# Two transformer layers with cross-attention, then a sparse-attention and recurrent block

A Trainium2 kernel in raw Bass, and a series of changes to it. Each change is traced through the code, then its result is given.

Each engine has a `Queue` that collects its instructions, and every marked instruction returns a token of semaphore and count that later instructions wait on. `gemm` streams the weights in chunks: SP loads them into a ring of four `raw` buffers, ACT and DVE split each chunk into a high and a low part, and TensorE sums three products for each 128 rows of a chunk in one half of the eight PSUM banks. `take_half` switches halves for every column group, so `on_group` can empty one half while the other is filled. Between chunks `gemm` pops closures from `urgent`, which issue head scaling and transposes of the previous group. Norms and head statistics share the two `xn` buffers guarded by `xn_free`, and the mixers place their tensors in areas from `base` that `handover()` separates.

## The inputs

The reference program's inputs, by name, type and shape:

~~~text
x: float32 [1, 512, 1024]
mem: float32 [1, 256, 1024]
ffn1_norm: float32 [2, 1024]
ffn1_w_gu: float32 [2, 1024, 5632]
ffn1_w_down: float32 [2, 2816, 1024]
mix_norm: float32 [2, 1024]
ev_w_in: float32 [1, 1024, 2304]
ev_q_gain: float32 [1, 64]
ev_k_gain: float32 [1, 64]
ev_sinks: float32 [1, 8]
ev_w_out: float32 [1, 1024, 1024]
od_w_in: float32 [1, 1024, 3072]
od_q_gain: float32 [1, 64]
od_k_gain: float32 [1, 64]
od_w_out: float32 [1, 1024, 1024]
xa_norm: float32 [2, 1024]
xa_mem_norm: float32 [2, 1024]
xa_w_q: float32 [2, 1024, 1024]
xa_w_kv: float32 [2, 1024, 2048]
xa_q_gain: float32 [2, 256]
xa_k_gain: float32 [2, 256]
xa_w_o: float32 [2, 1024, 1024]
ffn2_norm: float32 [2, 1024]
ffn2_w_gu: float32 [2, 1024, 5632]
ffn2_w_down: float32 [2, 2816, 1024]
norm_mix_pre_2: float32 [1, 1024]
w_in_2: float32 [1, 1024, 6216]
conv_w_2: float32 [1, 4, 1024]
conv_b_2: float32 [1, 1024]
rg_w_a_2: float32 [1, 16, 64, 64]
rg_b_a_2: float32 [1, 1024]
rg_w_x_2: float32 [1, 16, 64, 64]
rg_b_x_2: float32 [1, 1024]
rg_lambda_2: float32 [1, 1024]
idx_k_ln_g_2: float32 [1, 64]
idx_k_ln_b_2: float32 [1, 64]
w_rnn_out_2: float32 [1, 1024, 1024]
w_att_out_2: float32 [1, 1024, 1024]
w_o_2: float32 [1, 1024, 1024]
norm_mix_post_2: float32 [1, 1024]
norm_ffn_pre_2: float32 [1, 1024]
w_ffn_gate_2: float32 [1, 1024, 2816]
w_ffn_up_2: float32 [1, 1024, 2816]
w_ffn_down_2: float32 [1, 2816, 1024]
norm_ffn_post_2: float32 [1, 1024]
~~~

## The kernel

This version passes the check below. Parts that the changes do not touch are left out, as marked.

~~~python
from contextlib import ExitStack
import numpy as np
import concourse.bass as bass
from concourse import mybir
F32 = mybir.dt.float32
F32R = mybir.dt.float32r
ALU = mybir.AluOpType
AF = mybir.ActivationFunctionType
AX = mybir.AxisListType.X
P = 128
S = 512
NT = S // P
D = 1024
KD = D // P
FF = 2816
KF = FF // P
MEM = 256
EPS = 1e-6
NEG = -1.0e30
FLOOR = -3.0e38
TAKEN = -3.3e38
NRAW = 4
NW = 4
AHEAD = 3
class Sem:
    def __init__(self, handle):
        self.handle = handle
        self.count = 0
class Queue:
    def __init__(self, sem):
        self.sem = sem
        self.items = []
        self.met = {}
    def wait(self, *tokens):
        for t in tokens:
            if t is None:
                continue
            if isinstance(t, list):
                self.wait(*t)
                continue
            sem, value = t
            if self.met.get(sem, 0) < value:
                self.met[sem] = value
                self.items.append(lambda e, h=sem.handle, v=value: e.wait_ge(h, v))
    def do(self, fn, *tokens, mark=True):
        self.wait(*tokens)
        if not mark:
            self.items.append(fn)
            return None
        self.sem.count += 1
        self.items.append(lambda e, h=self.sem.handle: fn(e).then_inc(h, 1))
        return (self.sem, self.sem.count)
    def dma(self, out, in_, sem, *tokens):
        self.wait(*tokens)
        sem.count += 16
        self.items.append(lambda e, h=sem.handle: e.dma_start(out, in_).then_inc(h, 16))
        return (sem, sem.count)
    def now(self):
        return (self.sem, self.sem.count) if self.sem.count else None
    def play(self, engine):
        for item in self.items:
            item(engine)
class Bank:
    def __init__(self, ap):
        self.ap = ap
        self.free = []
class Area:
    def __init__(self, at):
        self.at = at
    def take(self, nc, name, shape, dt):
        n = 4 * int(np.prod(shape[1:]))
        t = nc.alloc_sbuf_tensor_at(name, shape, dt, offset=self.at)
        self.at += -(-n // 32) * 32
        return t
    def sub(self, skip=0):
        return Area(self.at + skip)
class Act:
    def __init__(self, hi, lo, n):
        self.hi, self.lo, self.n = hi, lo, n
        self.tok = {}
        self.free = []
def params_layout():
    names = []
    for l in range(2):
        names += [(f"ffn1_norm{l}", 8), (f"mix_norm{l}", 8), (f"xa_norm{l}", 8), (f"xa_mem_norm{l}", 8),
                  (f"ffn2_norm{l}", 8), (f"xa_q_gain{l}", 2), (f"xa_k_gain{l}", 2)]
    names += [("ev_q_gain", 1), ("ev_k_gain", 1), ("od_q_gain", 1), ("od_k_gain", 1), ("ev_sinks", 8),
              ("norm_mix_pre", 8), ("norm_ffn_pre", 8), ("conv_b", 8), ("rg_b_a", 8), ("rg_b_x", 8),
              ("rg_lambda", 8), ("conv_w", 32)]
    at, off = {}, 0
    for n, w in names:
        at[n] = (off, w)
        off += w
    return at, off
PRM, NPRM = params_layout()
MISC = {"ident": (0, 128), "strict": (128, 128), "causal": (256, 128), "cos": (384, 32), "sin": (416, 32)}
NMISC = 448
def program(nc, T, out, stop=None):
    ctx = ExitStack()
    def sb(name, shape, dt=F32, area=None):
        if area is None:
            return ctx.enter_context(nc.sbuf_tensor(name, shape, dt))
        return area.take(nc, name, shape, dt)
    def sem(name):
        return Sem(ctx.enter_context(nc.semaphore(name)))
    pe, act, dve, pool, sp = (Queue(sem("s_" + n)) for n in ("pe", "act", "dve", "pool", "sp"))
    s_st = sem("s_st")
    s_cst = sem("s_cst")
    banks = [Bank(ctx.enter_context(nc.psum_tensor(f"ps{i}", [P, 512], F32))) for i in range(8)]
    x = sb("x", [P, NT, D])
    hTh = sb("hTh", [P, KD, S], F32R)
    hTl = sb("hTl", [P, KD, S], F32R)
    hT = Act(hTh, hTl, S)
    raw = [sb(f"raw{i}", [P, 2, 512]) for i in range(NRAW)]
    wh = [sb(f"wh{i}", [P, 2, 512], F32R) for i in range(NW)]
    wl = [sb(f"wl{i}", [P, 2, 512], F32R) for i in range(NW)]
    s_raw = [sem(f"s_raw{i}") for i in range(NRAW)]
    xn = [sb(f"xn{i}", [P, D]) for i in range(2)]
    xn_free = [[], []]
    prm = sb("prm", [P, NPRM])
    misc = sb("misc", [P, NMISC])
    half = sb("half", [P, 64])
    stat = sb("stat", [P, 16])
    ident = misc[:, 0:128]
    base = -(-nc.sbuf_base // 64) * 64
    def par(name):
        o, w = PRM[name]
        return prm[:, o:o + w]
    def mis(name):
        o, w = MISC[name]
        return misc[:, o:o + w]
    t_cst = [sp.dma(prm[:, :], T["prm"], s_cst), sp.dma(misc[:, :], T["misc"], s_cst)][-1]
    s_x = [sem(f"s_x{t}") for t in range(NT)]
    xtok = [[sp.dma(x[:, t, :], T["x"][0, t * P:(t + 1) * P, :], s_x[t])] for t in range(NT)]
    t_half = pool.do(lambda e: e.memset(half[:, :], -0.5))
    def gate_up(name, wg, wu, a="h"):
        return (name, KD, [[(wg, c, 256, a, "A"), (wu, c, 256, a, "A")] for c in range(0, FF, 256)])
    def rows(name, w, K, widths, a="h", form="B", c0=0):
        groups = []
        for n in widths:
            groups.append([(w, c0, n, a, form)])
            c0 += n
        return (name, K, groups)
    GEMMS = []
    for l in range(2):
        wgu, wd = T["ffn1_w_gu"][l], T["ffn1_w_down"][l]
        GEMMS.append(gate_up(f"f1u{l}", wgu[:, 0:FF], wgu[:, FF:2 * FF]))
        GEMMS.append(rows(f"f1d{l}", wd, KF, [512, 512], "f"))
        if l == 0:
            w = T["ev_w_in"][0]
            GEMMS.append((f"in{l}", KD, [[(w, 0, 512, "h", "B")], [(w, 512, 256, "h", "B")], [(w, 1792, 512, "h", "B")],
                                         [(w, 768, 512, "h", "A")], [(w, 1280, 512, "h", "A")]]))
            GEMMS.append(rows(f"out{l}", T["ev_w_out"][0], KD, [512, 512]))
        else:
            w = T["od_w_in"][0]
            GEMMS.append(rows(f"in{l}", w, KD, [512] * 6))
            GEMMS.append(rows(f"out{l}", T["od_w_out"][0], KD, [512, 512]))
        GEMMS.append(rows(f"kv{l}", T["xa_w_kv"][l], KD, [512] * 4, "m"))
        GEMMS.append(rows(f"xq{l}", T["xa_w_q"][l], KD, [512] * 2))
        GEMMS.append(rows(f"xo{l}", T["xa_w_o"][l], KD, [512] * 2))
        wgu, wd = T["ffn2_w_gu"][l], T["ffn2_w_down"][l]
        GEMMS.append(gate_up(f"f2u{l}", wgu[:, 0:FF], wgu[:, FF:2 * FF]))
        GEMMS.append(rows(f"f2d{l}", wd, KF, [512, 512], "f"))
    w = T["w_in_2"][0]
    GEMMS.append(("idx", KD, [[(w, 3584, 512, "h", "B")], [(w, 4096, 72, "h", "B")]]))
    GEMMS.append(rows("qkv", w, KD, [512] * 3, c0=2048))
    GEMMS.append(("rnn", KD, [[(w, c, 256, "h", "A"), (w, 1024 + c, 256, "h", "A")] for c in range(0, 1024, 256)]))
    GEMMS.append(("ya", KD, [[seg] for c in range(0, 1024, 512)
                             for seg in ((w, 4168 + c, 512, "h", "A"), (T["w_rnn_out_2"][0], c, 512, "y", "A"))]))
    GEMMS.append(rows("gb", w, KD, [512] * 2, form="A", c0=5192))
    GEMMS.append(rows("yb", T["w_att_out_2"][0], KD, [512] * 2, form="A"))
    GEMMS.append(rows("wo", T["w_o_2"][0], KD, [512] * 2, "y"))
    GEMMS.append(gate_up("f3u", T["w_ffn_gate_2"][0], T["w_ffn_up_2"][0]))
    GEMMS.append(rows("f3d", T["w_ffn_down_2"][0], KF, [512, 512], "f"))
    stream = [(segs, kp) for _, K, groups in GEMMS for segs in groups for kp in range(K // 2)]
    first = {}
    n = 0
    for name, K, groups in GEMMS:
        first[name] = n
        n += len(groups) * K // 2
    spec = {g[0]: g for g in GEMMS}
    t_raw, t_hi, t_lo, t_used = {}, {}, {}, {}
    done = {"load": 0, "split": 0}
    def load(n):
        if n >= len(stream):
            return
        segs, kp = stream[n]
        r = n % NRAW
        old = n - NRAW
        o = 0
        for w, c, width, _, _ in segs:
            t_raw[n] = sp.dma(raw[r][:, :, o:o + width],
                              w[kp * 256:(kp + 1) * 256, c:c + width].rearrange("(c p) n -> p c n", p=P),
                              s_raw[r], t_hi.get(old), t_lo.get(old))
            o += width
    def split(n):
        if n >= len(stream):
            return
        W = sum(s[2] for s in stream[n][0])
        r, i = n % NRAW, n % NW
        src, hi, lo = raw[r][:, :, 0:W], wh[i][:, :, 0:W], wl[i][:, :, 0:W]
        t_hi[n] = act.do(lambda e: e.activation(hi, src, AF.Copy), t_raw[n], t_used.get(n - NW))
        t_lo[n] = dve.do(lambda e: e.tensor_tensor(lo, src, hi.bitcast(F32), ALU.subtract),
                         t_raw[n], t_hi[n], t_used.get(n - NW))
    def advance(n):
        while done["split"] <= n + AHEAD:
            while done["load"] < done["split"] + NRAW:
                load(done["load"])
                done["load"] += 1
            split(done["split"])
            done["split"] += 1
# ... lines 212 to 215 left out
    def flush():
        while later:
            later.pop(0)()
    def drain():
        while urgent:
            urgent.pop(0)()
        flush()
    def take_half():
        side[0] ^= 1
        return banks[4 * side[0]:4 * side[0] + 4]
    def gemm(name, acts, on_group, background_per_chunk=0):
        _, K, groups = spec[name]
        n = first[name]
        for g, segs in enumerate(groups):
            bk = take_half()
            jobs, o, b = [], 0, 0
            for _, _, width, a, form in segs:
                A = acts[a]
                if form == "A":
                    for j in range(width // P):
                        jobs.append((bk[b], A, "A", slice(o + j * P, o + (j + 1) * P), slice(0, A.n)))
                        b += 1
                else:
                    for t in range(A.n // P):
                        jobs.append((bk[b], A, "B", slice(o, o + width), slice(t * P, (t + 1) * P)))
                        b += 1
                o += width
            toks = []
            blocks = [[kp] for kp in range(K // 2)]
            if g == len(groups) - 1:
                blocks[-2:] = [[K // 2 - 2, K // 2 - 1]]
            for block in blocks:
                advance(n)
                for u in range(len(block)):
                    pe.wait(t_hi[n + u], t_lo[n + u])
                ks = [(2 * kp + kk, n + kp - block[0], kk) for kp in block for kk in range(2)]
                order = [(k, job) for k in ks for job in jobs] if len(block) == 1 else \
                        [(k, job) for job in jobs for k in ks]
                for (k, m, kk), (bank, A, form, wc, tc) in order:
                    i = m % NW
                    pe.wait(A.tok[k])
                    if k == 0:
                        pe.wait(bank.free)
                    Wh, Wl = wh[i][:, kk, wc], wl[i][:, kk, wc]
                    Ah, Al = A.hi[:, k, tc], A.lo[:, k, tc]
                    for q, (p0, p1) in enumerate(((Wh, Ah), (Wh, Al), (Wl, Ah)) if form == "A" else
                                                 ((Ah, Wh), (Ah, Wl), (Al, Wh))):
                        M = (wc.stop - wc.start) if form == "B" else A.n
                        end = k == K - 1 and q == 2
                        t = pe.do(lambda e, o_=bank.ap[:, 0:M], l_=p0, r_=p1, s_=(k == 0 and q == 0), e_=end:
                                  e.matmul(o_, l_, r_, start=s_, stop=e_),
                                  mark=end or (q == 2 and kk == 1 and bank is jobs[-1][0]))
                        if end:
                            toks.append(t)
                    t_used[m] = t
                for _ in block:
                    if urgent:
                        urgent.pop(0)()
                    for _ in range(background_per_chunk):
                        if background:
                            background.pop(0)()
                n += len(block)
            for job in jobs:
                job[1].free = [t_used[n - 1]]
            flush()
            on_group(g, [j[0] for j in jobs], toks)
    def rstd(src, dst, scale, *tokens):
        t = pool.do(lambda e: e.tensor_scalar(dst, src, scale, EPS, ALU.mult, ALU.add), *tokens)
        w = dst.shape[1]
        return pool.do(lambda e: e.tensor_tensor(dst, dst, half[:, 0:w], ALU.pow), t, t_half)
    def halves(src, A, k, cols, tokens, scale=None):
        hi, lo = A.hi[:, k, cols], A.lo[:, k, cols]
        if scale is None:
            t = act.do(lambda e: e.activation(hi, src, AF.Copy), tokens, A.free)
            t2 = dve.do(lambda e: e.tensor_tensor(lo, src, hi.bitcast(F32), ALU.subtract), t, tokens, A.free)
        else:
            t = act.do(lambda e: e.activation(hi, src, AF.Copy, scale=scale), tokens, A.free)
            t2 = dve.do(lambda e: e.scalar_tensor_tensor(lo, src, scale, hi.bitcast(F32), ALU.mult, ALU.subtract),
                        t, tokens, A.free)
        A.tok[k] = [t, t2]
        return t2
    def norm(src, toks, gain, A):
        nt = A.n // P
        last = {}
        for t in range(nt):
            b = t % 2
            buf = xn[b]
            t1 = act.do(lambda e, t=t, buf=buf: e.activation(buf[:, :], src[:, t, :], AF.Square,
                                                             accum_out=stat[:, t:t + 1]), toks[t], xn_free[b],
                        stat_free)
            t2 = rstd(stat[:, t:t + 1], stat[:, 8 + t:9 + t], 1.0 / D, t1, stat_free)
            t3 = dve.do(lambda e, t=t, buf=buf: e.tensor_scalar(buf[:, :], src[:, t, :], stat[:, 8 + t:9 + t], None,
                                                                ALU.mult), t1, t2, toks[t])
            for c in range(KD):
                if t == 0:
                    pe.wait(banks[c].free)
                last[c] = pe.do(lambda e, c=c, t=t, buf=buf: e.transpose(banks[c].ap[:, t * P:(t + 1) * P],
                                                                         buf[:, c * P:(c + 1) * P], ident),
                                t3, t_cst, mark=t == nt - 1 or c == KD - 1)
            xn_free[b] = [last[KD - 1]]
        stat_free[:] = [t3]
        for c in range(KD):
            banks[c].free = [halves(banks[c].ap[:, 0:A.n], A, c, slice(0, A.n), last[c], gain[:, c:c + 1])]
    stat_free = []
    def add_to_x(scale):
        def on_group(g, bk, toks):
            for t in range(NT):
                xs = x[:, t, g * 512:(g + 1) * 512]
                tk = dve.do(lambda e, xs=xs, b=bk[t]: e.scalar_tensor_tensor(xs, b.ap[:, :], scale, xs, ALU.mult,
                                                                             ALU.add), toks[t], xtok[t])
                bk[t].free = [tk]
                xtok[t] = [tk]
        return on_group
    def handover():
        toks = [q.now() for q in (pe, act, dve, pool)]
        for q in (act, dve, pool):
            q.wait(*toks)
    def copy_out(engine, dst, src, *tokens):
        if engine is act:
            return act.do(lambda e: e.activation(dst, src, AF.Copy), *tokens)
        return engine.do(lambda e: e.tensor_copy(dst, src), *tokens)
    def head_rates(tmp, nt, nh, hd, width, ss, bk, toks, free):
        got = []
        for t in range(nt):
            sq = xn[t % 2][:, 0:nh * hd]
            e1 = copy_out(act, tmp[:, t, 0:width], bk[t].ap[:, 0:width], toks[t], free)
            e2 = act.do(lambda e, t=t, sq=sq: e.activation(sq, bk[t].ap[:, 0:nh * hd], AF.Square), toks[t],
                        xn_free[t % 2])
            bk[t].free = [e2]
            r = ss[:, t, 0:nh]
            t2 = dve.do(lambda e, r=r, sq=sq: e.tensor_reduce(r, sq.rearrange("p (h d) -> p h d", h=nh), AX, ALU.add),
                        e2)
            xn_free[t % 2] = [t2]
            got.append([e1, rstd(r, r, 1.0 / hd, t2)])
        return got
    def head_scale(tmp, got, nh, hd, ss, dst=None):
        tt = []
        for t, tok_ in enumerate(got):
            v = tmp[:, t, 0:nh * hd].rearrange("p (h d) -> p h d", h=nh)
            r = ss[:, t, 0:nh].unsqueeze(2).to_broadcast([P, nh, hd])
            for o in [v] if dst is None else dst(t):
                tk = dve.do(lambda e, o=o, v=v, r=r: e.tensor_tensor(o, v, r, ALU.mult), tok_)
            tt.append(tk)
        return tt
    def turn(tmp, tt, blocks, bk, dsts, gains, nt, last_use):
        toks = []
        for c in range(blocks):
            bank = bk[c]
            pe.wait(bank.free)
            for t in range(nt):
                tk = pe.do(lambda e, c=c, t=t, bank=bank: e.transpose(bank.ap[:, t * P:(t + 1) * P],
                                                                      tmp[:, t, c * P:(c + 1) * P], ident),
                           tt[t], mark=t == nt - 1)
            last_use.append(tk)
            if gains is None:
                q = act if c % 2 else dve
# ... lines 372 to 380 left out
        return toks
    def widths(lo, n):
        out_, o = [], 0
        for i in range(n):
            k0, k1 = lo(i)
            out_.append((k0, k1, o, (k1 - k0) * P))
            o += (k1 - k0) * P
        return out_, o
    def attend(st, tag, H, tiles, score, value, O, mode="softmax", bias=None, sink=None, scale=1.0, nk=NT,
# ... lines 390 to 392 left out
        PT = [sb(f"{tag}PT{i}", [P, nk, S], F32, st2 or st) for i in range(2)]
# ... lines 394 to 414 left out
        def first_half(h):
# ... lines 416 to 419 left out
            for n, group in enumerate(sgroups):
                bank = banks[n if causal else 2 * b + n]
                pe.wait(bank.free)
                for i in group:
                    k0, k1, o, W = spans[i]
# ... lines 425 to 494 left out
        def turn_head(h):
            b = h % 2
            cp = []
            for n, group in enumerate(groups):
                bank = banks[tbank + n]
                pe.wait(bank.free)
                at = 0
                for i in group:
# ... lines 503 to 518 left out
        def product(h):
            b = h % 2
            pe.wait(turned[h])
            t, finish = value(h, PT[b])
            PT_free[b] = [t]
            return finish
        finish = None
        for s in range(H + 3):
# ... lines 527 to 541 left out
            if 2 <= s < H + 2 and bias is None:
                finish = product(s - 2)
    def causal_scores(qT, kT, qtok, ktok, kv_of, dup):
        def score(h, i, dst, k0, k1):
            r = slice(64 * (h % 2), 64 * (h % 2) + 64)
            kb = kv_of(h) if dup else h // 2
            return pe.do(lambda e: e.matmul(dst, qT[r, h // 2, i * P:(i + 1) * P], kT[r, kb, k0 * P:k1 * P],
                                            start=True, stop=True), qtok[h // 2], ktok[kb])
        return score
    def pair_values(V, O, base, spans, causal, vtok):
        def value(h, PTb):
            pair = h // 2
            bank = banks[6 + pair % 2]
            if h % 2 == 0:
                pe.wait(bank.free)
            pe.wait(vtok)
            r = slice(64 * (h % 2), 64 * (h % 2) + 64)
            if causal:
                for kt in range(NT):
                    t = pe.do(lambda e, kt=kt: e.matmul(bank.ap[r, kt * P:S], V(h, kt), PTb[:, kt, kt * P:S],
                                                        start=kt == 0, stop=kt == NT - 1), mark=kt == NT - 1)
            else:
                for i, (k0, k1, o, W) in enumerate(spans):
                    for kt in range(k0, k1):
                        t = pe.do(lambda e, kt=kt, i=i, k0=k0, k1=k1: e.matmul(
                            bank.ap[r, i * P:(i + 1) * P], V(h, kt), PTb[:, kt, i * P:(i + 1) * P],
                            start=kt == k0, stop=kt == k1 - 1), mark=i == NT - 1 and kt == k1 - 1)
            def finish():
                bank.free = [halves(bank.ap[:, :], O, base + pair, slice(0, S), t)]
            return t, finish if h % 2 else None
        return value
    causal_tiles = widths(lambda i: (0, i + 1), NT)
    def even_mixer(st):
# ... lines 575 to 591 left out
        def on_group(g, bk, toks):
            if g == 0:
                got = head_rates(ta, NT, 8, 64, 512, ss, bk, toks, [])
                tt = []
                dve.wait(t_qs)
                act.wait(t_qs)
                urgent.append(lambda: tt.extend(head_scale(ta, got, 8, 64, ss)))
                urgent.append(lambda: tok["q"].extend(
                    turn(ta, tt, 4, bk, [qaT[:, c, :] for c in range(4)], [qs[:, :]] * 4, NT, [])))
            elif g == 1:
                got = head_rates(tk_, NT, 2, 64, 256, sk, bk, toks, [])
                tt = []
                def twice(t):
                    kdv = kd[:, t, :].rearrange("p (h u d) -> p h u d", h=2, u=2)
                    return [kdv[:, :, u, :] for u in range(2)]
                urgent.append(lambda: tt.extend(head_scale(tk_, got, 2, 64, sk, twice)))
                urgent.append(lambda: tok["k"].extend(
                    turn(kd, tt, 2, bk, [kaT[:, c, :] for c in range(2)], [par("ev_k_gain")] * 2, NT, [])))
            elif g == 2:
                for t in range(NT):
                    e1 = copy_out(act if t % 2 else dve, vb[:, t, :], bk[t].ap[:, :], toks[t])
                    bk[t].free = [e1]
                    tok["vb"].append(e1)
            else:
                for c in range(4):
                    if g == 3:
                        e1 = act.do(lambda e, c=c: e.activation(qbT[:, c, :], bk[c].ap[:, :], AF.Copy, scale=0.125),
                                    toks[c])
                    else:
                        e1 = copy_out(dve, kbT[:, c, :], bk[c].ap[:, :], toks[c])
                    bk[c].free = [e1]
                    tok["qb" if g == 3 else "kb"].append(e1)
# ... lines 624 to 630 left out
        attend(st.sub(), "eb", 8, causal_tiles, causal_scores(qbT, kbT, tok["qb"], tok["kb"], None, False),
                   pair_values(lambda h, kt: vb[:, kt, 64 * h:64 * h + 64], hT, 4, None, True, tok["vb"]),
                   hT, mode="stick")
    def odd_mixer(st):
        handover()
# ... lines 636 to 640 left out
        qT = sb("o_qT", [P, 8, S], F32, st)
        kT = sb("o_kT", [P, 8, S], F32, st)
        t_qs = dve.do(lambda e: e.tensor_scalar(qs[:, :], par("od_q_gain"), 0.125, None, ALU.mult), t_cst)
        act.wait(t_qs)
        dve.wait(t_qs)
        tok = {"q": [], "k": [], "v": []}
        def on_group(g, bk, toks):
            if g < 4:
                b = g % 2
                got = head_rates(tmp[b], NT, 8, 64, 512, ss[b], bk, toks, tmp_free[b])
                tt = []
                dst = qT if g < 2 else kT
                gain = qs[:, :] if g < 2 else par("od_k_gain")
                def go():
                    used = []
                    tok["q" if g < 2 else "k"].extend(
                        turn(tmp[b], tt, 4, bk, [dst[:, 4 * (g % 2) + c, :] for c in range(4)], [gain] * 4, NT, used))
                    tmp_free[b] = used
                urgent.append(lambda: tt.extend(head_scale(tmp[b], got, 8, 64, ss[b])))
                urgent.append(go)
            else:
                for t in range(NT):
                    e1 = copy_out(act if t % 2 else dve, v[:, t, 512 * (g - 4):512 * (g - 3)], bk[t].ap[:, :], toks[t])
                    bk[t].free = [e1]
                    tok["v"].append(e1)
        gemm("in1", {"h": hT}, on_group)
        drain()
        ob = [tmp[0][:, i, :] for i in range(4)]
        s_ob = [sem(f"s_ob{i}") for i in range(4)]
        t_ob, ob_free = {}, [tmp_free[0]] * 4
        def fetch(h):
            if h < 16:
                t_ob[h] = pool.dma(ob[h % 4], T["odb"][:, 512 * h:512 * (h + 1)], s_ob[h % 4], ob_free[h % 4])
        for h in range(3):
            fetch(h)
        def before(h):
            if h >= 1:
                ob_free[(h - 1) % 4] = [dve.now()]
            fetch(h + 3)
        attend(st.sub(), "oc", 16, causal_tiles, causal_scores(qT, kT, tok["q"], tok["k"], None, False),
                   pair_values(lambda h, kt: v[:, kt, 64 * h:64 * h + 64], hT, 0, None, True, tok["v"]),
                   hT, bias=lambda h, i, W: (ob[h % 4][:, 512 - W:512], [t_ob[h]]), before=before)
    def cross(st, l):
        handover()
        s_m = sem(f"s_mem{l}")
        mx_ = sb(f"c{l}m", [P, 2, D], F32, st)
        M = Act(sb(f"c{l}mh", [P, KD, MEM], F32R, st), sb(f"c{l}ml", [P, KD, MEM], F32R, st), MEM)
        tm = [sb(f"c{l}t{i}", [P, NT, 512], F32, st) for i in range(2)]
        tm_free = [[], []]
        v = sb(f"c{l}v", [P, 2, D], F32, st)
        ss = [sb(f"c{l}ss{i}", [P, NT, 2], F32, st) for i in range(2)]
        kT = sb(f"c{l}kT", [P, 8, MEM], F32, st)
        qT = sb(f"c{l}qT", [P, 8, S], F32, st)
        t_m = pool.dma(mx_[:, :, :], T["mem"][0].rearrange("(t p) d -> p t d", p=P), s_m)
        tok = {"q": [], "k": [], "v": []}
        gains = {n: par(f"xa_{n}_gain{l}") for n in "qk"}
        def heads(which, nt, dst, g, bk, toks):
            b = g % 2
            got = head_rates(tm[b], nt, 2, 256, 512, ss[b], bk, toks, tm_free[b])
            tt = []
            def go():
                used = []
                tok[which].extend(turn(tm[b], tt, 4, home, [dst[:, 4 * g + c, :] for c in range(4)],
                                       [gains[which][:, c % 2:c % 2 + 1] for c in range(4)], nt, used))
                tm_free[b] = used
            home = banks[4 * (banks.index(bk[0]) // 4):4 * (banks.index(bk[0]) // 4) + 4]
            urgent.append(lambda: tt.extend(head_scale(tm[b], got, 2, 256, ss[b])))
            urgent.append(go)
        def on_kv(g, bk, toks):
            if g < 2:
                heads("k", 2, kT, g, bk, toks)
            else:
                for t in range(2):
                    e1 = copy_out(act if t % 2 else dve, v[:, t, 512 * (g - 2):512 * (g - 1)], bk[t].ap[:, :], toks[t])
                    bk[t].free = [e1]
                    tok["v"].append(e1)
        norm(mx_, [[t_m]] * 2, par(f"xa_mem_norm{l}"), M)
        gemm(f"kv{l}", {"m": M}, on_kv)
        drain()
        norm(x, xtok, par(f"xa_norm{l}"), hT)
        gemm(f"xq{l}", {"h": hT}, lambda g, bk, toks: heads("q", 4, qT, g, bk, toks))
        drain()
        def score(h, i, dst, k0, k1):
            for c in range(2):
                t = pe.do(lambda e, c=c: e.matmul(dst, qT[:, 2 * h + c, i * P:(i + 1) * P], kT[:, 2 * h + c, :],
                                                  start=c == 0, stop=c == 1),
                          tok["q"][2 * h + c], tok["k"][2 * h + c], mark=c == 1)
            return t
        def value(h, PTb):
            pe.wait(tok["v"])
            done_ = []
            for c in range(2):
                bank = banks[6 + c]
                pe.wait(bank.free)
                for kt in range(2):
                    t = pe.do(lambda e, kt=kt, c=c: e.matmul(
                        banks[6 + c].ap[:, :], v[:, kt, 256 * h + c * P:256 * h + (c + 1) * P], PTb[:, kt, :],
                        start=kt == 0, stop=kt == 1), mark=kt == 1)
                done_.append(t)
            def finish():
                for c in range(2):
                    banks[6 + c].free = [halves(banks[6 + c].ap[:, :], hT, 2 * h + c, slice(0, S), done_[c])]
            return t, finish
        attend(st.sub(), f"cx{l}", 4, widths(lambda i: (0, 2), NT), score, value, hT, scale=1.0 / 16, nk=2)
    def sparse_mixer(st):
        handover()
        a0 = st.at
        vals = sb("s_v", [P, NT, 256], F32, st)
        qT = sb("s_qT", [P, 8, S], F32, st)
        kT = sb("s_kT", [P, 4, S], F32, st)
        spans, total = causal_tiles
        coef = sb("s_coef", [P, 8], F32, st)
        la = sb("s_la", [P, 5, 8], F32, st)
        sel = sb("s_sel", [P, total], F32, st)
        sc = sb("s_sc", [P, total], F32, st)
        iw = sb("s_iw", [P, NT, 8], F32, st)
        m8 = sb("s_m8", [P, 24], F32, st)
        a1 = st.at
        a2 = a1 + 32768
        tmp_area = Area(a1)
        tok = {"q": [], "k": [], "iq": [], "ik": [], "v": []}
        iqT = sb("s_iqT", [P, 4, S], F32, tmp_area)
        ikT = sb("s_ikT", [P, S], F32, tmp_area)
# ... lines 764 to 774 left out
        turns = [0]
        def rope(buf, t, nh, tok_):
            b = turns[0] % 2
            turns[0] += 1
            v3 = buf.rearrange("p (h d) -> p h d", d=64)
            x1, x2 = v3[:, :, 0:8], v3[:, :, 8:16]
            cs = mis("cos")[:, 8 * t:8 * t + 8].unsqueeze(1).to_broadcast([P, nh, 8])
            sn = mis("sin")[:, 8 * t:8 * t + 8].unsqueeze(1).to_broadcast([P, nh, 8])
            r = [rt[b][:, i, 0:8 * nh].rearrange("p (h d) -> p h d", d=8) for i in range(4)]
            pr = [pool.do(lambda e, o=o, a=a, c=c: e.tensor_tensor(o, a, c, ALU.mult), tok_, t_cst)
                  for o, a, c in ((r[0], x1, cs), (r[1], x2, sn), (r[2], x2, cs), (r[3], x1, sn))]
            pool.do(lambda e: e.tensor_tensor(x1, r[0], r[1], ALU.subtract), pr)
            return pool.do(lambda e: e.tensor_tensor(x2, r[2], r[3], ALU.add), pr)
# ... lines 788 to 795 left out
                def go():
                    tok["iq"] = turn(tq, tt, 4, bk, [iqT[:, c, :] for c in range(4)], None, NT, tq_free)
# ... lines 798 to 815 left out
            def go():
                tok["ik"] = turn(ti, tt, 1, bk, [ikT[:, :]], None, NT, [])
# ... lines 818 to 834 left out
            def go():
                if g < 2:
                    tok["q"].extend(turn(buf, tt, 4, bk, [qT[:, 4 * g + c, :] for c in range(4)], [0.125] * 4, NT,
                                         tq_free2 if g == 0 else tq_free3))
                else:
                    four[:] = bk
                    tok["k"] = turn(tq, tt, 4, bk, [kT[:, c, :] for c in range(4)], None, NT, [])
# ... lines 842 to 902 left out
            def start():
                t = pool.do(lambda e: e.affine_select(out=dg, in_=dg, compare_op=ALU.is_ge, fill=FLOOR, base=0,
                                                      pattern=[[-1, P]], channel_multiplier=1), sctok[i])
                best[i] = dve.do(lambda e: e.tensor_copy(w_, s_), t)
            def round_():
                t = dve.do(lambda e: e.max(m_, w_), best[i])
                best[i] = dve.do(lambda e: e.match_replace(w_, m_, w_, TAKEN), t)
            def end():
                t = dve.do(lambda e: e.tensor_tensor(w_, w_, s_, ALU.is_equal), best[i])
                best[i] = dve.do(lambda e: e.tensor_scalar(w_, w_, NEG, None, ALU.mult), t)
            return [start] + [round_] * 16 + [end]
        y_area = Area(a1)
        Y = Act(sb("s_Yh", [P, KD, S], F32R, y_area), sb("s_Yl", [P, KD, S], F32R, y_area), S)
# ... lines 916 to 929 left out
        def on_rnn(g, bk, toks):
# ... lines 931 to 950 left out
            def gates():
                for j in range(2):
                    c = 2 * g + j
                    for m, (w_, bias_, dst) in enumerate(((wa, "rg_b_a", ra), (wx, "rg_b_x", ri))):
                        bank = bk[2 * j + m]
                        pe.wait(bank.free)
                        tk = pe.do(lambda e, w_=w_, c=c, j=j, bank=bank: e.matmul(
                            bank.ap[:, :], w_[:, c, :], xc[:, j, :], start=True, stop=True), t_g, tc[j])
                        t1 = act.do(lambda e, bank=bank, dst=dst, j=j, c=c, bias_=bias_: e.activation(
                            dst[:, j, :], bank.ap[:, :], AF.Sigmoid, bias=par(bias_)[:, c:c + 1]), tk, fr["rest"])
                        bank.free = [t1]
                        ts.append(t1)
# ... lines 963 to 991 left out
        GB = sb("s_gb", [P, 8, S], F32, gb_area)
# ... lines 993 to 1012 left out
        def on_gb(g, bk, toks):
            for c in range(4):
                t1 = act.do(lambda e, c=c: e.activation(GB[:, 4 * g + c, :], bk[c].ap[:, :], AF.Sigmoid), toks[c])
                bk[c].free = [t1]
                gtok[4 * g + c] = t1
# ... lines 1018 to 1028 left out
        Z = Act(sb("s_Zh", [P, KD, S], F32R, Area(a1 + 16384)), sb("s_Zl", [P, KD, S], F32R, Area(a0 + 4096)), S)
        def on_yb(g, bk, toks):
            for c in range(4):
                k = 4 * g + c
                t1 = dve.do(lambda e, c=c, k=k: e.tensor_tensor(GB[:, k, :], GB[:, k, :], bk[c].ap[:, :], ALU.mult),
                            toks[c], gtok[k])
                bk[c].free = [t1]
                t2 = dve.do(lambda e, k=k: e.tensor_tensor(GB[:, k, :], GB[:, k, :], Mg[:, k, :], ALU.add), t1, mtok[k])
                halves(GB[:, k, :], Z, k, slice(0, S), t2)
        gemm("yb", {"h": hT}, on_yb)
        post_norm(Area(a2 + 16384), "wo", {"y": Z}, "s_", T["norm_mix_post_2"])
    def post_norm(area, name, acts, tag, gain):
        gb = sb(tag + "pg", [P, D], F32, area)
        s_p = sem(tag + "s_pg")
        t_p = pool.dma(gb[:, :], gain.partition_broadcast(P), s_p)
        held = []
        gemm(name, acts, lambda g, bk, toks: held.append((bk, toks)))
        def tile(t):
            b = t % 2
            two = [(held[g][0][t], held[g][1][t], slice(512 * g, 512 * g + 512)) for g in range(2)]
            t1 = [act.do(lambda e, k=k, c=c, g=g: e.activation(xn[b][:, c], k.ap[:, :], AF.Square,
                                                              accum_out=stat[:, 4 * g + t:4 * g + t + 1]),
                         tk, xn_free[b], stat_free) for g, (k, tk, c) in enumerate(two)]
            r = stat[:, 8 + t:9 + t]
            t2 = pool.do(lambda e: e.tensor_tensor(r, stat[:, t:t + 1], stat[:, 4 + t:5 + t], ALU.add), t1, stat_free)
            t2 = rstd(r, r, 1.0 / D, t2)
            t3 = [dve.do(lambda e, k=k, c=c: e.scalar_tensor_tensor(xn[b][:, c], k.ap[:, :], r, gb[:, c], ALU.mult,
                                                                    ALU.mult), t1, t2, t_p) for k, _, c in two]
            for k, _, _ in two:
                k.free = [t3[1]]
            t4 = dve.do(lambda e: e.tensor_tensor(x[:, t, :], x[:, t, :], xn[b][:, :], ALU.add), t3, xtok[t])
            xtok[t] = [t4]
            xn_free[b] = [t4]
            return t4
        for t in range(NT):
            t4 = tile(t)
        stat_free[:] = [t4]
    def ffn(up, down, tag, after):
        area = Area(base)
        handover()
        F = Act(sb(tag + "Fh", [P, KF, S], F32R, area), sb(tag + "Fl", [P, KF, S], F32R, area), S)
# ... lines 1070 to 1072 left out
        def on_group(g, bk, toks):
            for j in range(2):
                t1 = act.do(lambda e, j=j: e.activation(sg[j][:, :], bk[j].ap[:, :], AF.Silu), toks[j], sg_free[j])
                bk[j].free = [t1]
                t2 = dve.do(lambda e, j=j: e.tensor_tensor(pr[j][:, :], sg[j][:, :], bk[2 + j].ap[:, :], ALU.mult),
                            t1, toks[2 + j], pr_free[j])
                bk[2 + j].free = [t2]
                sg_free[j] = [t2]
                pr_free[j] = [halves(pr[j][:, :], F, 2 * g + j, slice(0, S), t2)]
        gemm(up, {"h": hT}, on_group)
        after(area, down, {"f": F})
    def half_added(area, name, acts):
        gemm(name, acts, add_to_x(0.5))
    def whole():
        for l in range(2):
            norm(x, xtok, par(f"ffn1_norm{l}"), hT)
            ffn(f"f1u{l}", f"f1d{l}", f"f1{l}", half_added)
            if stop == f"f1{l}":
                return
            norm(x, xtok, par(f"mix_norm{l}"), hT)
            (even_mixer if l == 0 else odd_mixer)(Area(base))
            gemm(f"out{l}", {"h": hT}, add_to_x(1.0))
            if stop == f"mix{l}":
                return
            cross(Area(base), l)
            gemm(f"xo{l}", {"h": hT}, add_to_x(1.0))
            if stop == f"xa{l}":
                return
            norm(x, xtok, par(f"ffn2_norm{l}"), hT)
            ffn(f"f2u{l}", f"f2d{l}", f"f2{l}", half_added)
            if stop == f"f2{l}":
                return
        sparse_mixer(Area(base))
        if stop == "sp":
            return
        norm(x, xtok, par("norm_ffn_pre"), hT)
        ffn("f3u", "f3d", "f3", lambda area, name, acts: post_norm(area, name, acts, "f3", T["norm_ffn_post_2"]))
    whole()
    for t in range(NT):
        sp.dma(out[0, t * P:(t + 1) * P, :], x[:, t, :], s_st, xtok[t])
    sp.wait((s_st, s_st.count))
    with nc.Block() as block:
        block.sync(lambda e: sp.play(e))
        block.tensor(lambda e: pe.play(e))
        block.scalar(lambda e: act.play(e))
        block.vector(lambda e: dve.play(e))
# ... lines 1119 to 1139 left out
_DIRECT = ["x", "mem", "ffn1_w_gu", "ffn1_w_down", "ev_w_in", "ev_w_out", "od_w_in", "od_w_out", "xa_w_q", "xa_w_kv",
# ... lines 1141 to 1147 left out
    def col(v):
        return v.reshape(-1, P).T
    def twice(v):
        return np.concatenate([v, v]).reshape(P, 1)
# ... lines 1152 to 1167 left out
def kernel(**inputs):
    import concourse.bacc as _bacc
    from concourse.bass_utils import run_bass_kernel_spmd as _run
    nc = _bacc.Bacc("TRN2", target_bir_lowering=False, num_devices=1)
    arrays, T = {}, {}
    for name, a in lay_out(inputs).items():
        arrays[f"in_{name}"] = a
        T[name] = nc.dram_tensor(f"in_{name}", a.shape, mybir.dt.from_np(a.dtype), kind="ExternalInput").ap()
    out = nc.dram_tensor("out_x", (1, S, D), F32, kind="ExternalOutput").ap()
    program(nc, T, out)
    r = _run(nc, [arrays], core_ids=[0])
    return r.results[0]["out_x"]
~~~

## The check

Each version is built for the chip and then run in the instruction-level simulator with its race detector on. The run must end, and the outputs must be finite and agree with the reference within bounds. A version can fail by a data race (a PSUM bank conflict among them), a semaphore race, a deadlock, NaN or inf, wrong values, a read of memory that it has not written, or a refusal by the build. The simulator fills memory that was never written with NaN and refuses most reads of bytes that still belong to an earlier tile.

## Change 1, to the kernel above

~~~diff
--- before.py
+++ after.py
@@ -155,7 +155,7 @@
             w = T["od_w_in"][0]
             GEMMS.append(rows(f"in{l}", w, KD, [512] * 6))
             GEMMS.append(rows(f"out{l}", T["od_w_out"][0], KD, [512, 512]))
-        GEMMS.append(rows(f"kv{l}", T["xa_w_kv"][l], KD, [512] * 4, "m"))
+        GEMMS.append((f"kv{l}", KD, [[(T["xa_w_kv"][l], c, 512, "m", "B")] for c in (1024, 1536, 0, 512)]))
         GEMMS.append(rows(f"xq{l}", T["xa_w_q"][l], KD, [512] * 2))
         GEMMS.append(rows(f"xo{l}", T["xa_w_o"][l], KD, [512] * 2))
         wgu, wd = T["ffn2_w_gu"][l], T["ffn2_w_down"][l]
@@ -317,6 +317,40 @@
         for c in range(KD):
             banks[c].free = [halves(banks[c].ap[:, 0:A.n], A, c, slice(0, A.n), last[c], gain[:, c:c + 1])]
     stat_free = []
+    def pair_rates(p, src, buf, junk, toks, c0):
+        got = []
+        for t in (2 * p, 2 * p + 1):
+            b, r0, r1 = buf(t), stat[:, c0 + t:c0 + t + 1], stat[:, 8 + c0 + t:9 + c0 + t]
+            t1 = act.do(lambda e, t=t, r0=r0: e.activation(junk(t), src(t), AF.Square, accum_out=r0), toks[t],
+                        xn_free[t % 2], stat_free)
+            t2 = rstd(r0, r1, 1.0 / D, t1, stat_free)
+            got.append(dve.do(lambda e, t=t, b=b, r1=r1: e.tensor_scalar(b, src(t), r1, None, ALU.mult), t1, t2,
+                              toks[t]))
+        return got
+    def pair_turn(p, buf, got, gain, A, four):
+        cols = slice(256 * p, 256 * p + 256)
+        for j in range(4):
+            bank = four[j]
+            pe.wait(bank.free)
+            for u in range(2):
+                c = 2 * j + u
+                for i, t in enumerate((2 * p, 2 * p + 1)):
+                    tk = pe.do(lambda e, c=c, u=u, i=i, t=t, bank=bank: e.transpose(
+                        bank.ap[:, 256 * u + i * P:256 * u + (i + 1) * P], buf(t)[:, c * P:(c + 1) * P], ident),
+                        got[i], t_cst, mark=u == 1 and i == 1)
+            his = [act.do(lambda e, u=u, c=2 * j + u, bank=bank: e.activation(
+                A.hi[:, c, cols], bank.ap[:, 256 * u:256 * u + 256], AF.Copy, scale=gain[:, c:c + 1]), tk, A.free)
+                for u in range(2)]
+            for u in range(2):
+                c = 2 * j + u
+                lo = dve.do(lambda e, u=u, c=c, bank=bank: e.scalar_tensor_tensor(
+                    A.lo[:, c, cols], bank.ap[:, 256 * u:256 * u + 256], gain[:, c:c + 1],
+                    A.hi[:, c, cols].bitcast(F32), ALU.mult, ALU.subtract), his, A.free)
+                A.tok[c] = (A.tok[c] if p else []) + his + [lo]
+            bank.free = [lo]
+        for t in (0, 1):
+            xn_free[t] = [tk]
+        stat_free[:] = got
     def add_to_x(scale):
         def on_group(g, bk, toks):
             for t in range(NT):
@@ -680,18 +714,27 @@
         attend(st.sub(), "oc", 16, causal_tiles, causal_scores(qT, kT, tok["q"], tok["k"], None, False),
                    pair_values(lambda h, kt: v[:, kt, 64 * h:64 * h + 64], hT, 0, None, True, tok["v"]),
                    hT, bias=lambda h, i, W: (ob[h % 4][:, 512 - W:512], [t_ob[h]]), before=before)
-    def cross(st, l):
+    def cross_memory(st, l):
         handover()
-        s_m = sem(f"s_mem{l}")
-        mx_ = sb(f"c{l}m", [P, 2, D], F32, st)
+        s_m = [sem(f"s_mem{l}{t}") for t in range(2)]
         M = Act(sb(f"c{l}mh", [P, KD, MEM], F32R, st), sb(f"c{l}ml", [P, KD, MEM], F32R, st), MEM)
+        junk = sb(f"c{l}j", [P, 2, D], F32, st.sub())
+        t_m = [pool.dma(xn[t][:, :], T["mem"][0][t * P:(t + 1) * P, :], s_m[t], xn_free[t]) for t in range(2)]
+        got = []
+        tile = lambda t: xn[t][:, :]
+        def turn_():
+            at = 4 * (1 - side[0])
+            pair_turn(0, tile, got, par(f"xa_mem_norm{l}"), M, banks[at:at + 4])
+        urgent.append(lambda: got.extend(pair_rates(0, tile, tile, lambda t: junk[:, t, :], t_m, 4)))
+        urgent.extend([lambda: None] * 3 + [turn_])
+        return st, M
+    def cross(st, M, l):
         tm = [sb(f"c{l}t{i}", [P, NT, 512], F32, st) for i in range(2)]
         tm_free = [[], []]
         v = sb(f"c{l}v", [P, 2, D], F32, st)
         ss = [sb(f"c{l}ss{i}", [P, NT, 2], F32, st) for i in range(2)]
         kT = sb(f"c{l}kT", [P, 8, MEM], F32, st)
         qT = sb(f"c{l}qT", [P, 8, S], F32, st)
-        t_m = pool.dma(mx_[:, :, :], T["mem"][0].rearrange("(t p) d -> p t d", p=P), s_m)
         tok = {"q": [], "k": [], "v": []}
         gains = {n: par(f"xa_{n}_gain{l}") for n in "qk"}
         def heads(which, nt, dst, g, bk, toks):
@@ -707,17 +750,22 @@
             urgent.append(lambda: tt.extend(head_scale(tm[b], got, 2, 256, ss[b])))
             urgent.append(go)
         def on_kv(g, bk, toks):
-            if g < 2:
-                heads("k", 2, kT, g, bk, toks)
+            if g >= 2:
+                heads("k", 2, kT, g - 2, bk, toks)
             else:
                 for t in range(2):
-                    e1 = copy_out(act if t % 2 else dve, v[:, t, 512 * (g - 2):512 * (g - 1)], bk[t].ap[:, :], toks[t])
+                    e1 = copy_out(act if t % 2 else dve, v[:, t, 512 * g:512 * (g + 1)], bk[t].ap[:, :], toks[t])
                     bk[t].free = [e1]
                     tok["v"].append(e1)
-        norm(mx_, [[t_m]] * 2, par(f"xa_mem_norm{l}"), M)
+        got = [[], []]
+        four = [banks[i] for i in (2, 3, 6, 7)]
+        for p in range(2):
+            urgent.append(lambda p=p: got[p].extend(pair_rates(
+                p, lambda t: x[:, t, :], lambda t: xn[t % 2][:, :], lambda t: xn[t % 2][:, :], xtok, 0)))
+            urgent.append(lambda: None)
+            urgent.append(lambda p=p: pair_turn(p, lambda t: xn[t % 2][:, :], got[p], par(f"xa_norm{l}"), hT, four))
         gemm(f"kv{l}", {"m": M}, on_kv)
         drain()
-        norm(x, xtok, par(f"xa_norm{l}"), hT)
         gemm(f"xq{l}", {"h": hT}, lambda g, bk, toks: heads("q", 4, qT, g, bk, toks))
         drain()
         def score(h, i, dst, k0, k1):
@@ -1091,10 +1139,11 @@
                 return
             norm(x, xtok, par(f"mix_norm{l}"), hT)
             (even_mixer if l == 0 else odd_mixer)(Area(base))
+            memory = cross_memory(Area(base), l)
             gemm(f"out{l}", {"h": hT}, add_to_x(1.0))
             if stop == f"mix{l}":
                 return
-            cross(Area(base), l)
+            cross(*memory, l)
             gemm(f"xo{l}", {"h": hT}, add_to_x(1.0))
             if stop == f"xa{l}":
                 return
~~~

The change queues the memory norm into the `out` GEMM and the `x` norm into the `kv` GEMM through `urgent`, and computes the V columns before the K columns. Two things are to be checked: whether `xn` keeps each normalised tile until `pair_turn` has transposed it, and whether banks 2, 3, 6 and 7 carry no live `kv` results when `pair_turn` writes them.

`cross_memory` queues five entries on `urgent`: the memory `pair_rates`, three empty ones and `turn_`. `gemm` pops one per chunk, four per group, so `turn_` is issued in the second `out` group, and `add_to_x` between them does not touch `xn`. `cross` queues six: rates, empty, `pair_turn`, twice. The first `kv` group pops pair 0 and the rates of pair 1; the second pops the last `pair_turn`. For these two groups `on_kv` only calls `copy_out`; `head_rates` first writes `xn` after group 2. The `Square` of pair 1 waits on `xn_free`, the last transpose of pair 0, and TensorE completes matmuls in program order. Each tile stands until transposed.

`M.n` is 256, so a `kv` group has two jobs, in `bk[0]` and `bk[1]`: banks 0 and 1, or 4 and 5. Within `kv`, besides `pair_turn`, only the K `turn` uses the others, and it is queued after group 2. For what `out` left there, `pair_turn` does `pe.wait(bank.free)`, and it ends with `bank.free = [lo]`, where `lo` waited on `his`. No live result is overwritten.

Verdict: it passes the check.

Result: the version passed the check.

## Change 2, on top of change 1

~~~diff
--- before.py
+++ after.py
@@ -155,7 +155,7 @@
             w = T["od_w_in"][0]
             GEMMS.append(rows(f"in{l}", w, KD, [512] * 6))
             GEMMS.append(rows(f"out{l}", T["od_w_out"][0], KD, [512, 512]))
-        GEMMS.append((f"kv{l}", KD, [[(T["xa_w_kv"][l], c, 512, "m", "B")] for c in (1024, 1536, 0, 512)]))
+        GEMMS.append(rows(f"kv{l}", T["xa_w_kv"][l], KD, [512] * 4, "m"))
         GEMMS.append(rows(f"xq{l}", T["xa_w_q"][l], KD, [512] * 2))
         GEMMS.append(rows(f"xo{l}", T["xa_w_o"][l], KD, [512] * 2))
         wgu, wd = T["ffn2_w_gu"][l], T["ffn2_w_down"][l]
@@ -750,11 +750,11 @@
             urgent.append(lambda: tt.extend(head_scale(tm[b], got, 2, 256, ss[b])))
             urgent.append(go)
         def on_kv(g, bk, toks):
-            if g >= 2:
-                heads("k", 2, kT, g - 2, bk, toks)
+            if g < 2:
+                heads("k", 2, kT, g, bk, toks)
             else:
                 for t in range(2):
-                    e1 = copy_out(act if t % 2 else dve, v[:, t, 512 * g:512 * (g + 1)], bk[t].ap[:, :], toks[t])
+                    e1 = copy_out(act if t % 2 else dve, v[:, t, 512 * (g - 2):512 * (g - 1)], bk[t].ap[:, :], toks[t])
                     bk[t].free = [e1]
                     tok["v"].append(e1)
         got = [[], []]
~~~

The change puts the `kv` GEMM back to K columns first and V columns last, with the branches and offsets of `on_kv` swapped to suit. Two things are to be checked: whether the column order in `GEMMS` agrees with the branches of `on_kv`, and whether no `head_rates` call writes `xn` between a `pair_rates` and the `pair_turn` that reads its tiles.

`rows` lists the column groups 0, 512, 1024, 1536. `on_kv` sends `g < 2` to `heads("k", 2, kT, g, bk, toks)` and the others to `v` at `512 * (g - 2)`. K columns fill `kT`, V columns fill `v`; order and branches agree.

`cross` queues six `urgent` entries, and the first `kv` group pops four: rates of pair 0, an empty one, `pair_turn` of pair 0, rates of pair 1. The last has ACT square `x` tile 2 into `xn[0]`, where DVE then puts the normalised tile. Its `pair_turn` is popped only in group 1. In between, `on_group` for group 0 calls `heads`, and `head_rates` issues at once: ACT squares the bank into `xn[t % 2]`, waiting on `toks[t]` and `xn_free[t % 2]`.

`xn_free[0]` still names the transposes of pair 0. `toks[0]` ends matmuls whose weight splits were queued before the rates of pair 1. Neither covers the `Square` of tile 2, so two ACT writes of `xn[0]` are unordered, and the buffer's normalised tile has not been transposed yet.

Verdict: it fails with a data race.

Result: the version failed with a data race.

~~~text
RaceCondition: Single-core race (core 0)
WRITE(xn0) without proper synchronization with prior op WRITE(xn0) which is Activation instruction #343, but this WRITE is only synchronized with Activation instructions through #331.
Prior Instruction I-18404 : ACT Activation wait:S[s_dve]>=464 out=[dt.float32@xn0_set:[[1024, 128], [1, 1024]], dt.float32@stat_set+2:[[16, 128], [1, 1]]] in=[dt.float32@x_set+2048:[[4096, 128], [1, 1024]], 0, 1, 0] func=ActivationFunctionType.Square  update:S[s_act]++1
Current Instruction I-18408 : ACT Activation out=[dt.float32@xn0_set:[[1024, 128], [1, 512]]] in=[dt.float32@ps4_set:[[512, 128], [1, 512]], 0, 1, 0] func=ActivationFunctionType.Square  update:S[s_act]++1
~~~

## Change 3, on top of change 1

~~~diff
--- before.py
+++ after.py
@@ -155,7 +155,7 @@
             w = T["od_w_in"][0]
             GEMMS.append(rows(f"in{l}", w, KD, [512] * 6))
             GEMMS.append(rows(f"out{l}", T["od_w_out"][0], KD, [512, 512]))
-        GEMMS.append((f"kv{l}", KD, [[(T["xa_w_kv"][l], c, 512, "m", "B")] for c in (1024, 1536, 0, 512)]))
+        GEMMS.append(rows(f"kv{l}", T["xa_w_kv"][l], KD, [512] * 4, "m"))
         GEMMS.append(rows(f"xq{l}", T["xa_w_q"][l], KD, [512] * 2))
         GEMMS.append(rows(f"xo{l}", T["xa_w_o"][l], KD, [512] * 2))
         wgu, wd = T["ffn2_w_gu"][l], T["ffn2_w_down"][l]
@@ -718,14 +718,14 @@
         handover()
         s_m = [sem(f"s_mem{l}{t}") for t in range(2)]
         M = Act(sb(f"c{l}mh", [P, KD, MEM], F32R, st), sb(f"c{l}ml", [P, KD, MEM], F32R, st), MEM)
-        junk = sb(f"c{l}j", [P, 2, D], F32, st.sub())
+        junk = sb(f"c{l}j", [P, D], F32, st.sub())
         t_m = [pool.dma(xn[t][:, :], T["mem"][0][t * P:(t + 1) * P, :], s_m[t], xn_free[t]) for t in range(2)]
         got = []
         tile = lambda t: xn[t][:, :]
         def turn_():
             at = 4 * (1 - side[0])
             pair_turn(0, tile, got, par(f"xa_mem_norm{l}"), M, banks[at:at + 4])
-        urgent.append(lambda: got.extend(pair_rates(0, tile, tile, lambda t: junk[:, t, :], t_m, 4)))
+        urgent.append(lambda: got.extend(pair_rates(0, tile, tile, lambda t: junk[:, :], t_m, 4)))
         urgent.extend([lambda: None] * 3 + [turn_])
         return st, M
     def cross(st, M, l):
@@ -750,11 +750,11 @@
             urgent.append(lambda: tt.extend(head_scale(tm[b], got, 2, 256, ss[b])))
             urgent.append(go)
         def on_kv(g, bk, toks):
-            if g >= 2:
-                heads("k", 2, kT, g - 2, bk, toks)
+            if g < 2:
+                heads("k", 2, kT, g, bk, toks)
             else:
                 for t in range(2):
-                    e1 = copy_out(act if t % 2 else dve, v[:, t, 512 * g:512 * (g + 1)], bk[t].ap[:, :], toks[t])
+                    e1 = copy_out(act if t % 2 else dve, v[:, t, 512 * (g - 2):512 * (g - 1)], bk[t].ap[:, :], toks[t])
                     bk[t].free = [e1]
                     tok["v"].append(e1)
         got = [[], []]
~~~

The change returns the `kv` GEMM and `on_kv` to K columns first, and shrinks `junk` to one tile that both memory `Square` passes write. Two things are to be checked: whether `xn` still holds the output of `pair_rates` when `pair_turn` transposes it, and whether both writes of `junk` are ordered against each other and against the later use of those bytes.

In `out`, the memory `pair_rates` is popped first and `turn_` fifth, with no writer of `xn` between (`add_to_x` does not touch it), so the memory tiles in `xn` survive. In `kv` the first group pops four entries, ending with the rates of `x` pair 1. `on_kv` then calls `heads` for `g < 2`, and `head_rates` squares into `xn[t % 2]` while `xn_free` still names the transposes of pair 0. Pair 1 is transposed only in group 1, so this is a fault in `kv`.

`junk(t)` now gives the same bytes for both memory tiles. The first `Square` waits on `t_m[0]`, `xn_free[0]` and `stat_free`; the second on `t_m[1]`, `xn_free[1]` and `stat_free`. All these tokens are older than the first `Square`, and nothing stands between the two on ACT. The Trainium skill ("ScalarE: Activation LUTs") states that back-to-back ACTIVATEs overlap, so the second write of `junk` is unordered. The later use as `tm[0]` is ordered through `M.tok` and the `kv` matmuls.

The `junk` clash lies in `out`, so it is met before the `xn` one. No instruction reads `junk`, so on a chip only the `xn` fault would spoil values.

Verdict: it fails with a data race.

Result: the version failed with a data race.

~~~text
RaceCondition: Single-core race (core 0)
WRITE(c0j_84) without proper synchronization with prior op WRITE(c0j_84) which is Activation instruction #312, but this WRITE is only synchronized with Activation instructions through #309.
Prior Instruction I-18339 : ACT Activation wait:S[s_mem00]>=16 out=[dt.float32@c0j_84_set:[[1024, 128], [1, 1024]], dt.float32@stat_set+4:[[16, 128], [1, 1]]] in=[dt.float32@xn0_set:[[1024, 128], [1, 1024]], 0, 1, 0] func=ActivationFunctionType.Square  update:S[s_act]++1
Current Instruction I-18341 : ACT Activation wait:S[s_mem01]>=16 out=[dt.float32@c0j_84_set:[[1024, 128], [1, 1024]], dt.float32@stat_set+5:[[16, 128], [1, 1]]] in=[dt.float32@xn1_set:[[1024, 128], [1, 1024]], 0, 1, 0] func=ActivationFunctionType.Square  update:S[s_act]++1
~~~

## Change 4, on top of change 1

~~~diff
--- before.py
+++ after.py
@@ -129,9 +129,10 @@
     def mis(name):
         o, w = MISC[name]
         return misc[:, o:o + w]
+    s_x = [sem(f"s_x{t}") for t in range(NT)]
+    xtok = [[sp.dma(x[:, t, :], T["x"][0, t * P:(t + 1) * P, :], s_x[t])] for t in range(2)]
     t_cst = [sp.dma(prm[:, :], T["prm"], s_cst), sp.dma(misc[:, :], T["misc"], s_cst)][-1]
-    s_x = [sem(f"s_x{t}") for t in range(NT)]
-    xtok = [[sp.dma(x[:, t, :], T["x"][0, t * P:(t + 1) * P, :], s_x[t])] for t in range(NT)]
+    xtok += [[sp.dma(x[:, t, :], T["x"][0, t * P:(t + 1) * P, :], s_x[t])] for t in range(2, NT)]
     t_half = pool.do(lambda e: e.memset(half[:, :], -0.5))
     def gate_up(name, wg, wu, a="h"):
         return (name, KD, [[(wg, c, 256, a, "A"), (wu, c, 256, a, "A")] for c in range(0, FF, 256)])
@@ -765,7 +766,6 @@
             urgent.append(lambda: None)
             urgent.append(lambda p=p: pair_turn(p, lambda t: xn[t % 2][:, :], got[p], par(f"xa_norm{l}"), hT, four))
         gemm(f"kv{l}", {"m": M}, on_kv)
-        drain()
         gemm(f"xq{l}", {"h": hT}, lambda g, bk, toks: heads("q", 4, qT, g, bk, toks))
         drain()
         def score(h, i, dst, k0, k1):
~~~

The change issues the loads of the first two `x` tiles ahead of the constants, and removes the `drain()` between the `kv` and `xq` GEMMs. Two things are to be checked: whether every reader of `x`, `prm` and `misc` still waits on a token covering its load, and whether the `urgent` entries left from K finish before `xq` reuses their `tm`, `ss` and banks.

The `sp` queue now issues `x` tiles 0 and 1, `prm`, `misc`, then tiles 2 and 3. Each tile keeps its own `s_x[t]`, and `xtok` is still four entries in tile order, so `norm` waits on the right load through `toks[t]`. Both constants add 16 to `s_cst`, and `t_cst` is the second token, value 32, which needs both loads complete. Transposes in `norm` wait on `t_cst`, and its gains are read behind them.

K heads run after `kv` groups 2 and 3. Group 3 pops the first two entries; the second `head_scale` and `go` are left. `xq` pops them after chunks 0 and 1 of its group 0. Their `home` is the half of `kv` group 3, and `take_half` gave `xq` group 0 the other half. Q's first `heads` uses `tm[0]`, whose `tm_free[0]` was set in `kv` group 3; the second uses `tm[1]` after the leftover `go` has set `tm_free[1]`. The reduce into `ss[b]` waits on `e2`, which ACT issues after its wait on that `free`. `tok["k"]` is complete before `score` runs.

Verdict: it passes the check.

Result: the version passed the check.

## Change 5, to the kernel above

~~~diff
--- before.py
+++ after.py
@@ -129,9 +129,10 @@
     def mis(name):
         o, w = MISC[name]
         return misc[:, o:o + w]
+    s_x = [sem(f"s_x{t}") for t in range(NT)]
+    xtok = [[sp.dma(x[:, t, :], T["x"][0, t * P:(t + 1) * P, :], s_x[t])] for t in range(2)]
     t_cst = [sp.dma(prm[:, :], T["prm"], s_cst), sp.dma(misc[:, :], T["misc"], s_cst)][-1]
-    s_x = [sem(f"s_x{t}") for t in range(NT)]
-    xtok = [[sp.dma(x[:, t, :], T["x"][0, t * P:(t + 1) * P, :], s_x[t])] for t in range(NT)]
+    xtok += [[sp.dma(x[:, t, :], T["x"][0, t * P:(t + 1) * P, :], s_x[t])] for t in range(2, NT)]
     t_half = pool.do(lambda e: e.memset(half[:, :], -0.5))
     def gate_up(name, wg, wu, a="h"):
         return (name, KD, [[(wg, c, 256, a, "A"), (wu, c, 256, a, "A")] for c in range(0, FF, 256)])
@@ -155,7 +156,7 @@
             w = T["od_w_in"][0]
             GEMMS.append(rows(f"in{l}", w, KD, [512] * 6))
             GEMMS.append(rows(f"out{l}", T["od_w_out"][0], KD, [512, 512]))
-        GEMMS.append(rows(f"kv{l}", T["xa_w_kv"][l], KD, [512] * 4, "m"))
+        GEMMS.append((f"kv{l}", KD, [[(T["xa_w_kv"][l], c, 512, "m", "B")] for c in (1024, 1536, 0, 512)]))
         GEMMS.append(rows(f"xq{l}", T["xa_w_q"][l], KD, [512] * 2))
         GEMMS.append(rows(f"xo{l}", T["xa_w_o"][l], KD, [512] * 2))
         wgu, wd = T["ffn2_w_gu"][l], T["ffn2_w_down"][l]
~~~

The change loads two `x` tiles before the constants and lists the `kv` column groups as 1024, 1536, 0, 512, leaving `cross` as it was. Two things are to be checked: whether `xtok` and `t_cst` still cover all loads their readers depend on, and whether the columns each `kv` group computes are those its branch of `on_kv` stores in `kT` or `v`.

The `sp` queue issues `x` tiles 0 and 1, then `prm` and `misc`, then tiles 2 and 3. `xtok` still holds one token per tile on its own `s_x[t]`, in order 0 to 3. Each constant adds 16 to `s_cst`, and `t_cst` carries the value 32, reached only when both have landed. The readers' waits cover their loads.

`rows` gave `kv` groups 0 and 1 the columns 0 and 512, and `on_kv` passes `g < 2` to `heads("k", 2, kT, g, bk, toks)`; groups 2 and 3, columns 1024 and 1536, go to `v`. So the first 1024 columns of `xa_w_kv` are K and the rest V. The new list makes groups 0 and 1 compute columns 1024 and 1536, while `on_kv` still tests `g < 2`.

V columns are therefore normalised per head, multiplied by the K gain and stored in `kT`, and K columns are copied into `v` by the `else` branch. All shapes and tokens still match, so nothing stops the kernel. `score` multiplies queries by V, `value` sums K, and the error enters `x` through `xo` in both layers.

Verdict: it gives wrong values.

Result: the version gave wrong values.

~~~text
output 0 (1, 512, 1024): relative error 1.388e+00 (under 2e-2 is asked for); farthest at (0, 229, 1): -28.338062286376953 for 61.078853607177734
~~~

## Change 6, on top of change 1

~~~diff
--- before.py
+++ after.py
@@ -155,7 +155,7 @@
             w = T["od_w_in"][0]
             GEMMS.append(rows(f"in{l}", w, KD, [512] * 6))
             GEMMS.append(rows(f"out{l}", T["od_w_out"][0], KD, [512, 512]))
-        GEMMS.append((f"kv{l}", KD, [[(T["xa_w_kv"][l], c, 512, "m", "B")] for c in (1024, 1536, 0, 512)]))
+        GEMMS.append(rows(f"kv{l}", T["xa_w_kv"][l], KD, [512] * 4, "m"))
         GEMMS.append(rows(f"xq{l}", T["xa_w_q"][l], KD, [512] * 2))
         GEMMS.append(rows(f"xo{l}", T["xa_w_o"][l], KD, [512] * 2))
         wgu, wd = T["ffn2_w_gu"][l], T["ffn2_w_down"][l]
@@ -718,14 +718,14 @@
         handover()
         s_m = [sem(f"s_mem{l}{t}") for t in range(2)]
         M = Act(sb(f"c{l}mh", [P, KD, MEM], F32R, st), sb(f"c{l}ml", [P, KD, MEM], F32R, st), MEM)
-        junk = sb(f"c{l}j", [P, 2, D], F32, st.sub())
+        junk = sb(f"c{l}j", [P, D], F32, st.sub())
         t_m = [pool.dma(xn[t][:, :], T["mem"][0][t * P:(t + 1) * P, :], s_m[t], xn_free[t]) for t in range(2)]
         got = []
         tile = lambda t: xn[t][:, :]
         def turn_():
             at = 4 * (1 - side[0])
             pair_turn(0, tile, got, par(f"xa_mem_norm{l}"), M, banks[at:at + 4])
-        urgent.append(lambda: got.extend(pair_rates(0, tile, tile, lambda t: junk[:, t, :], t_m, 4)))
+        urgent.append(lambda: got.extend(pair_rates(0, tile, tile, lambda t: junk[:, :], t_m, 4)))
         urgent.extend([lambda: None] * 3 + [turn_])
         return st, M
     def cross(st, M, l):
~~~

The change lists the `kv` column groups in ascending order again and reduces `junk` to one tile shared by both memory `Square` passes, leaving `on_kv` untouched. Two things are to be checked: whether the two writes of `junk` are safely ordered, and whether the columns computed by each `kv` group match the branch of `on_kv` that stores them in `v` or `kT`.

`junk` is now `[P, D]`, and `lambda t: junk[:, :]` returns it for both memory tiles. In `pair_rates` the `Square` of tile 0 waits on `t_m[0]`, `xn_free[0]` and `stat_free`. Its `rstd` and `tensor_scalar` go to the pool and DVE queues, so the next ACT entry is the `Square` of tile 1, waiting on `t_m[1]`, `xn_free[1]` and `stat_free`. Every one of those tokens was made before the first `Square` was queued. The Trainium skill ("ScalarE: Activation LUTs") states that back-to-back ACTIVATEs overlap, so place in the queue does not order the two writes of `junk`. They race.

`rows` lists columns 0, 512, 1024, 1536, while `on_kv` stores `g < 2` in `v` and sends `g >= 2` to `heads("k", ...)`. K columns land in `v` and V columns in `kT`, a second fault that would give wrong values.

The race is met first: the memory `pair_rates` is popped after the first chunk of `out`, and `kv` is a later GEMM. No instruction reads `junk`, so on a chip that clash alone would spoil nothing, but the race detector refuses it.

Verdict: it fails with a data race.

Result: the version failed with a data race.

~~~text
RaceCondition: Single-core race (core 0)
WRITE(c0j_84) without proper synchronization with prior op WRITE(c0j_84) which is Activation instruction #312, but this WRITE is only synchronized with Activation instructions through #309.
Prior Instruction I-18333 : ACT Activation wait:S[s_mem00]>=16 out=[dt.float32@c0j_84_set:[[1024, 128], [1, 1024]], dt.float32@stat_set+4:[[16, 128], [1, 1]]] in=[dt.float32@xn0_set:[[1024, 128], [1, 1024]], 0, 1, 0] func=ActivationFunctionType.Square  update:S[s_act]++1
Current Instruction I-18335 : ACT Activation wait:S[s_mem01]>=16 out=[dt.float32@c0j_84_set:[[1024, 128], [1, 1024]], dt.float32@stat_set+5:[[16, 128], [1, 1]]] in=[dt.float32@xn1_set:[[1024, 128], [1, 1024]], 0, 1, 0] func=ActivationFunctionType.Square  update:S[s_act]++1
~~~
